# A change to a kernel

A Trainium2 kernel in Tile. Each change is traced through the code before it is run; then its result is given, and at the end why.

## The inputs

From the reference program:

~~~python
D_MODEL = 1024
BATCH = 1
SEQ = 1024
DEPTH = 1
EPS = 1e-6
NEG_INF = -1e30
Q_BLOCK = 128
MLA_HEADS = 8
MLA_NOPE = 64
MLA_ROPE = 32
MLA_V = 64
MLA_Q_RANK = 384
MLA_KV_RANK = 256
ROPE_THETA = 10000.0
NSA_HEADS = 8
NSA_KV_HEADS = 2
NSA_REP = NSA_HEADS // NSA_KV_HEADS
NSA_DH = 64
L_CMP = 32
D_CMP = 16
CMP_HID = 128
L_SEL = 64
N_SEL = 16
W_WIN = 512
D_MIX = MLA_HEADS * MLA_V + NSA_HEADS * NSA_DH
NSA_KV = NSA_KV_HEADS * NSA_DH
D_IN = MLA_Q_RANK + MLA_KV_RANK + MLA_ROPE + NSA_HEADS * NSA_DH + 6 * NSA_KV + 3 * NSA_HEADS
D_FF = 2816
CONV_W = 3
kernel_name = 'mla_nsa_hybrid_convffn'
_drawn_inputs = setup_inputs
def setup_inputs(seed: int = 0) -> dict:
    key = jax.random.key(seed)
    ks = jax.random.split(key, 20)
    f32 = jnp.float32
    L = DEPTH
    def nrm(k, shape, fan_in):
        return jax.random.normal(k, shape, f32) * (fan_in ** -0.5)
    def gain(k, shape):
        return 1.0 + 0.01 * jax.random.normal(k, shape, f32)
    return {
        'x': jax.random.normal(ks[0], (BATCH, SEQ, D_MODEL), f32),
        'attn_norm': gain(ks[1], (L, D_MODEL)),
        'w_in': nrm(ks[2], (L, D_MODEL, D_IN), D_MODEL),
        'q_norm': gain(ks[3], (L, MLA_Q_RANK)),
        'kv_norm': gain(ks[4], (L, MLA_KV_RANK)),
        'w_uq': nrm(ks[5], (L, MLA_Q_RANK, MLA_HEADS * (MLA_NOPE + MLA_ROPE)), MLA_Q_RANK),
        'w_ukv': nrm(ks[6], (L, MLA_KV_RANK, MLA_HEADS * (MLA_NOPE + MLA_V)), MLA_KV_RANK),
        'cmp_pos_k': 0.1 * jax.random.normal(ks[7], (L, L_CMP, NSA_DH), f32),
        'cmp_pos_v': 0.1 * jax.random.normal(ks[8], (L, L_CMP, NSA_DH), f32),
        'cmp_k_w1': nrm(ks[9], (L, L_CMP, NSA_DH, CMP_HID), L_CMP * NSA_DH),
        'cmp_k_w2': nrm(ks[10], (L, CMP_HID, NSA_DH), CMP_HID),
        'cmp_v_w1': nrm(ks[11], (L, L_CMP, NSA_DH, CMP_HID), L_CMP * NSA_DH),
        'cmp_v_w2': nrm(ks[12], (L, CMP_HID, NSA_DH), CMP_HID),
        'w_o': nrm(ks[13], (L, D_MIX, D_MODEL), D_MIX),
        'ffn_norm': gain(ks[14], (L, D_MODEL)),
        'w_up': nrm(ks[15], (L, D_MODEL, 2 * D_FF), D_MODEL),
        'conv_w': nrm(ks[16], (L, CONV_W, 2 * D_FF), CONV_W),
        'conv_b': 0.01 * jax.random.normal(ks[17], (L, 2 * D_FF), f32),
        'w_down': nrm(ks[18], (L, D_FF, D_MODEL), D_FF),
        'final_norm': gain(ks[19], (D_MODEL,)),
    }
def setup_inputs(seed=0):
    import zlib
    import numpy as np
    out = dict(_drawn_inputs(seed))
    spreads = {}
    factors = {'attn_norm': 8.0,
     'q_norm': 8.0,
     'kv_norm': 8.0,
     'cmp_pos_k': 8.0,
     'ffn_norm': 32.247,
     'conv_b': 32.195,
     'final_norm': 32.258,
     'cmp_pos_v': 8.0}
    for name, (base, spread) in spreads.items():
        noise = np.random.default_rng([zlib.crc32(name.encode()), seed]).standard_normal(out[name].shape)
        drawn = base * np.exp(spread * noise) if base else spread * noise
        out[name] = jnp.asarray(drawn.astype(out[name].dtype))
    for name, factor in factors.items():
        out[name] = (out[name] * factor).astype(out[name].dtype)
    return out
~~~

## The kernel

This version passes the check below. Lines that stand in the diff are not repeated here, as marked.

~~~python
from contextlib import ExitStack
import numpy as np
import concourse.bass as bass
import concourse.tile as tile
from concourse import mybir
from concourse._compat import with_exitstack
F32 = mybir.dt.float32
F32R = mybir.dt.float32r
AF = mybir.ActivationFunctionType
OP = mybir.AluOpType
AX = mybir.AxisListType.X
PSUM = bass.MemoryType.PSUM
DRAM = bass.MemoryType.DRAM
P = 128
T = 1024
DM = 1024
NQ = T // P
KD = DM // P
RANK_Q, RANK_KV = 384, 256
NF = 2816 // P
EPS = 1e-6
BIG = 1e30
TOP = 3e38
NCMP = 63
MLA_SCALE = 96 ** -0.5
SLOPES = [2.0 ** -(h + 1) for h in range(8)]
C_AN, C_QN, C_KVN, C_FN, C_ON = 0, 8, 11, 13, 21
C_CW, C_CB = 29, 29 + 3 * 2 * NF
C_PK = C_CB + 2 * NF
C_PV = C_PK + 32
# ... lines 31 to 38 stand in the diff
    sb = ctx.enter_context(tc.tile_pool(name="sb", bufs=1))
    ps = ctx.enter_context(tc.tile_pool(name="ps", bufs=1, space=PSUM))
    dr = ctx.enter_context(tc.tile_pool(name="dr", bufs=1, space=DRAM))
    uid = [0]
    def nm(s):
        uid[0] += 1
        return f"{s}{uid[0]}"
    def big(shape, dt=F32, name="s"):
        return sb.tile(shape, dt, name=nm(name), tag="s", bufs=NS)
    def half(shape, dt=F32, name="h"):
# ... lines 49 to 54 stand in the diff
        return ps.tile([P, 2, 512], F32, name=nm("A"), tag="A", bufs=2)
    def psB():
        return ps.tile([P, 512], F32, name=nm("B"), tag="B", bufs=4)
    mm = nc.tensor.matmul
    act = nc.scalar.activation
    dve = nc.vector
    pool = nc.gpsimd
    load = nc.sync.dma_start
    move = nc.sync.dma_start
    def f(t):
        return t.bitcast(F32)
    def sub(e, o, a, b):
        if e == "dve":
            dve.tensor_tensor(out=o, in0=a, in1=f(b), op=OP.subtract)
        else:
            pool.tensor_tensor(out=o, in0=a, in1=f(b), op=OP.subtract)
    def split(x, he="act", le="pool", new=big):
        hi, lo = new(list(x.shape), F32R, "hi"), new(list(x.shape), F32R, "lo")
        if he == "act":
            act(hi, x, AF.Copy)
        else:
            dve.tensor_copy(hi, x)
        sub(le, lo, x, hi)
        return hi, lo
    def split_g(x, g):
        hi, lo = big(list(x.shape), F32R, "hi"), big(list(x.shape), F32R, "lo")
        act(hi, x, AF.Copy, scale=g)
        dve.scalar_tensor_tensor(lo, x, g, f(hi), op0=OP.mult, op1=OP.subtract)
        return hi, lo
    prm = const([P, NPRM], name="prm")
    load(prm, io["prm"])
    ident = const([P, P], name="ident")
    load(ident, io["ident"])
    ones = const([P, P], name="ones")
    dve.memset(ones, 1.0)
    def col(c, n=1):
        return prm[:, c:c + n]
    def sumsq(acc, x, first):
        if first:
            act(acc, x, AF.Square)
            return
        s = big(list(x.shape), name="sq") if x.shape[-1] > 512 else half(list(x.shape), name="sq")
        act(s, x, AF.Square)
        pool.tensor_tensor(out=acc, in0=s, in1=acc, op=OP.add)
    def rms(rs, acc, n):
        nb = acc.shape[-1] // P
        cs = []
        for c in range(0, nb, 4):
            b = psB()
            for k in range(4):
                mm(b[:, k:k + 1], acc[:, (c + k) * P:(c + k + 1) * P], ones[:, 0:1], start=True, stop=True)
            v, t = small([P, 4], "rmv", 2), small([P, 4], "rmt", 2)
            r = small([P, 4], "rmr", 10)
            dve.tensor_scalar(v, b[:, :4], 1.0 / n, EPS, op0=OP.mult, op1=OP.add)
            act(t, v, AF.Sqrt)
            dve.reciprocal(r, t)
            dve.tensor_tensor(out=t, in0=r, in1=r, op=OP.mult)
            dve.tensor_tensor(out=t, in0=t, in1=v, op=OP.mult)
            dve.tensor_scalar(t, t, -0.5, 1.5, op0=OP.mult, op1=OP.add)
            dve.tensor_tensor(out=r, in0=r, in1=t, op=OP.mult)
            b = psB()
            for k in range(4):
                mm(b[:, k * P:(k + 1) * P], r[:, k:k + 1].to_broadcast([P, P]), ident, start=True, stop=True)
            dve.tensor_copy(rs[:, c * P:(c + 4) * P], b)
# ... lines 119 to 125 stand in the diff
    xh, xl = [], []
# ... lines 127 to 134 stand in the diff
        h, l = split_g(x, col(C_AN + k))
        xh.append(h)
        xl.append(l)
        sumsq(sq, x, k == 0)
    def mm3(outs, wh, wl, hs, ls, start, stop):
        n = len(outs)
        for c in range(n):
            mm(outs[c], wh, hs[c], start=start, stop=False)
            mm(outs[c], wh, ls[c], start=False, stop=False)
        for c in range(n):
            mm(outs[c], wl, hs[c], start=False, stop=stop)
# ... lines 146 to 152 stand in the diff
            dve.scalar_tensor_tensor(t[m, c * 512:(c + 1) * 512], outs[c], scale, rs[m, c * 512:(c + 1) * 512],
                                     op0=OP.mult, op1=OP.mult)
        return t
    groups = []
    for m in range(3):
        if m < 2:
            a = psA()
            groups.append([a[:, 0], a[:, 1]])
        else:
            groups.append([psB(), psB()])
    for k in range(KD):
        for m in range(3):
            wh, wl = first_w[m]
            mm3(groups[m], wh[:, k], wl[:, k], halves(xh[k]), halves(xl[k]), k == 0, k == KD - 1)
# ... lines 167 to 179 stand in the diff
    for c in range(2):
        s = slice(c * 512, (c + 1) * 512)
        dve.tensor_tensor(out=e1[0:24, s], in0=o[c][0:24], in1=rs_x[0:24, s], op=OP.mult)
# ... lines 183 to 205 stand in the diff
            rows = slice(64 * g, 64 * g + 64)
            for par in range(2):
                for j in range(2):
                    v = src[rows, :]
                    a = bass.AP(tensor=v.tensor, offset=v.offset + 16 * j + par, ap=[v.ap[0], [2, 8], [16, 63]])
                    pos = prm[rows, pos0 + 16 * par + 8 * j:pos0 + 16 * par + 8 * j + 8]
                    dve.tensor_tensor(out=bt[j][64 * par:64 * par + 64, :, g, :], in0=a,
                                      in1=pos[:, :, None].to_broadcast([64, 8, 63]), op=OP.add)
        b = psB()
# ... lines 215 to 221 stand in the diff
    vcb = const([P, P], name="vcb")
    pool.memset(kcb, 0.0)
    pool.memset(vcb, 0.0)
    hid, w2 = compress(kc_t, C_PK, "ck_w1", "ck_w2")
    b = psB()
    for g in range(2):
        mm(b[64 * g:64 * g + 64, :63], w2, hid[:, g], start=True, stop=True)
    for g in range(2):
        dve.tensor_copy(kcb[64 * g:64 * g + 64, 64 * g:64 * g + 63], b[64 * g:64 * g + 64, :63])
    hid, w2 = compress(vc_t, C_PV, "cv_w1", "cv_w2")
    b = psB()
    for g in range(2):
# ... lines 234 to 239 stand in the diff
            t = evac_scaled(dense_z(io["w_in"][m0 + i]), 1.0, rs_x, name=name)
            sumsq(acc, t, i == 0)
            ts.append(t)
        rs = big([P, T], name="rs" + name)
        rc = rms(rs, acc, rank)
# ... lines 245 to 250 stand in the diff
        return d
    def mask_into(d, op, lim):
        m = big(list(d.shape), name="m")
        pool.tensor_scalar(m, d, lim, BIG, op0=op, op1=OP.mult)
        pool.tensor_tensor(out=d, in0=d, in1=m, op=OP.add)
    d_sel = distance([P, T], [[-1, T]], T - P, "dsel", big)
    mask_into(d_sel, OP.is_lt, 0.0)
    d_win = distance([P, 640], [[-1, 640]], 512, "dwin", const)
    mask_into(d_win, OP.is_lt, 0.0)
    mask_into(d_win, OP.is_ge, 512.0)
    d_cmp = distance([P, NQ, 64], [[P, NQ], [-16, 64]], -31, "dcmp", const)
    mask_into(d_cmp, OP.is_lt, 0.0)
    ncopy = [0]
    def copy_out(o, b):
        ncopy[0] += 1
        if ncopy[0] % 2:
            act(o, b, AF.Copy)
        else:
            dve.tensor_copy(o, b)
    def soft_row(passes, n, d, scale, total):
        seg = 1 if n <= 512 else 2
        w = n // seg
        a = psA()
        for j, (lh, rh) in enumerate(passes):
            for s in range(seg):
                mm(a[:, s, :w], lh, rh[:, s * w:(s + 1) * w], start=j == 0, stop=j == len(passes) - 1)
        p = big([P, n], name="p")
        low = small([P, 1], "low", 8)
        dve.tensor_tensor_reduce(out=p.rearrange("p (a b) -> p a b", a=seg), in0=a[:, :seg, :w],
                                 in1=d.rearrange("p (a b) -> p a b", a=seg), scale=scale, scalar=TOP,
                                 op0=OP.add, op1=OP.min, accum_out=low)
        act(p, p, AF.Exp, bias=low, scale=-1.0, accum_out=total)
        return p
    class Unit:
        def __init__(self, rows, value, sink):
            self.rows, self.value, self.sink = rows, value, sink
            self.pt = {}
            self.nb = [r["n"] // P for r in rows]
        def scores(self, y):
            r = self.rows[y]
            r["p"] = soft_row(r["passes"], r["n"], r["d"], r["scale"], r["total"])
        def turn(self, y):
            x, z = divmod(y, 2)
            nb = self.nb[y]
            for q in range((nb + 3) // 4):
                n = min(4, nb - 4 * q)
                b = psB()
                for k in range(n):
                    nc.tensor.transpose(b[:, k * P:(k + 1) * P], self.rows[y]["p"][:, (4 * q + k) * P:(4 * q + k + 1) * P],
                                        ident)
                if (x, q) not in self.pt:
                    self.pt[x, q] = big([P, 4, 2, P], name="pt")
                copy_out(self.pt[x, q][:, :n, z, :], b[:, :n * P].rearrange("p (k c) -> p k c", k=n))
        def values(self):
            o = psB()
            last = max(self.nb)
            for k in range(last):
                for x in range(2):
                    z = 0 if k < self.nb[2 * x] else 1
# ... lines 310 to 317 stand in the diff
            u.turn(y)
            if y == 3:
                u.values()
        for item in units:
            if callable(item):
                todo.append(item)
                continue
            for y in range(4):
                item.scores(y)
                todo.append((item, y))
                while sum(not callable(t) for t in todo) > lag:
                    t = todo.pop(0)
# ... lines 330 to 367 stand in the diff
            low = small([P, 8], "lowc", 3)
            dve.tensor_reduce(out=low, in_=s, op=OP.min, axis=AX)
            pool.tensor_tensor(out=s, in0=s, in1=low[:, :, None].to_broadcast([P, 8, 64]), op=OP.subtract)
            pool.tensor_tensor(out=s, in0=s, in1=neg_slope[:, :, None].to_broadcast([P, 8, 64]), op=OP.mult)
            act(s, s, AF.Exp)
            dve.tensor_reduce(out=tot[:, 0:8].rearrange("p (g r) -> p r g", g=2), in_=s.rearrange("p (r g) n -> p r g n", r=4),
                              op=OP.add, axis=AX)
            b = psB()
            for r in range(4):
                nc.tensor.transpose(b[:, r * P:(r + 1) * P], s.rearrange("p (r g) n -> p r (g n)", r=4)[:, r], ident)
            t = half([P, 512], name="tc")
            copy_out(t, b)
            b = psB()
            mm(b, vcb, t, start=True, stop=True)
            copy_out(raw[0].rearrange("p r c -> p (r c)"), b)
        def rows(kd, d, kb, br, rp):
            n = (i + 1 - kb) * P
            out_ = []
# ... lines 386 to 392 stand in the diff
        def unit(kd, d, kb, br, rp, v0):
            def value(g, k):
                k += kb
                return vsw[k // 4][:, k % 4, v0 + 64 * g:v0 + 64 * g + 64]
            def sink(o):
                copy_out(raw[br][:, 2 * rp:2 * rp + 2, :].rearrange("p r c -> p (r c)"), o)
            return Unit(rows(kd, d, kb, br, rp), value, sink)
        def finish():
            b = psB()
            nc.tensor.transpose(b[:24, :P], tot, ident)
            r = small([24, P], "rn", 2)
            dve.tensor_tensor(out=r, in0=b[:24, :P], in1=e1[0:24, q], op=OP.mult)
            dve.reciprocal(r, r)
            if i == 0:
                dve.memset(r[0:8, 0:31], 0.0)
            scr = dr.tile([24, P], F32, name=nm("scr"))
            move(scr, r)
            acc = None
            for br in range(3):
                rb = half([P, 4, P], name="rb")
                for g in range(2):
                    move(rb[64 * g:64 * g + 64], bass.AP(tensor=scr.tensor, offset=scr.offset + (8 * br + 4 * g) * P,
                                                        ap=[[0, 64], [P, 4], [1, P]]))
                o = raw[br]
                pool.tensor_tensor(out=o, in0=o, in1=rb, op=OP.mult)
                if br:
                    pool.tensor_tensor(out=o, in0=o, in1=raw[br - 1], op=OP.add)
            move(spill_n[:, :, q], raw[2])
        kb = max(0, i - 4)
        us = [unit(ksd, d_sel, 0, 1, 0, 0), unit(ksd, d_sel, 0, 1, 1, 0),
              unit(kwd, d_win, kb, 2, 0, 128), unit(kwd, d_win, kb, 2, 1, 128)]
        return [us[0], compressed, us[1], us[2], us[3], finish]
# ... lines 425 to 522 stand in the diff
            rb = big([P, T], name="rbm")
            for a in range(2):
                move(rb[64 * a:64 * a + 64], bass.AP(tensor=scr.tensor, offset=scr.offset + a * T, ap=[[0, 64], [1, T]]))
# ... lines 526 to 543 stand in the diff
    for c in range(2):
        s = slice(c * 512, (c + 1) * 512)
        sq = half([P, 512], name="sq2")
        x2 = []
# ... lines 548 to 558 stand in the diff
            sumsq(sq, x, m == 0)
            x2.append(x)
        rs = half([P, 512], name="rs2")
        rms(rs, sq, DM)
        for m in range(KD):
            x = x2[m]
            dve.scalar_tensor_tensor(x, x, col(C_FN + m), rs, op0=OP.mult, op1=OP.mult)
            act(nh[m][:, s], x, AF.Copy)
            pool.tensor_tensor(out=nl[m][:, s], in0=x, in1=f(nh[m])[:, s], op=OP.subtract)
    hid_t = []
    def conv(a, m, o):
        a = a.rearrange("p a b -> p (a b)")
        w = [col(C_CW + j * 2 * NF + m) for j in range(3)]
        act(o, a, AF.Identity, bias=col(C_CB + m), scale=w[2])
        dve.scalar_tensor_tensor(o[:, 1:], a[:, :T - 1], w[1], o[:, 1:], op0=OP.mult, op1=OP.add)
        dve.scalar_tensor_tensor(o[:, 2:], a[:, :T - 2], w[0], o[:, 2:], op0=OP.mult, op1=OP.add)
# ... lines 575 to 581 stand in the diff
                for k in range(KD):
                    mm(a[:, c], wh[:, k], nh[k][:, s], start=k == 0, stop=False)
                    mm(a[:, c], wh[:, k], nl[k][:, s], start=False, stop=False)
                    mm(a[:, c], wl[:, k], nh[k][:, s], start=False, stop=k == KD - 1)
            o = big([P, T], name="hc")
            conv(a, j * NF + m, o)
            if j == 0:
# ... lines 589 to 603 stand in the diff
                mm(acc[m], wh[:, ms], al, start=False, stop=False)
                mm(acc[m], wl[:, ms], ah, start=False, stop=k == NF - 1)
# ... lines 606 to 612 stand in the diff
            hs.append(x)
        rs = half([P, 512], name="rs3")
        rms(rs, sq, DM)
        for m in range(KD):
            dve.scalar_tensor_tensor(hs[m], hs[m], col(C_ON + m), rs, op0=OP.mult, op1=OP.mult)
            move(out[m * P:(m + 1) * P, s], hs[m])
def layout(inputs):
    a = {k: np.asarray(v) for k, v in inputs.items()}
    f4 = np.float32
    def cols(v):
        return np.asarray(v, f4).reshape(-1, P).T
    d = {}
    d["xT"] = a["x"][0].T
    w = a["w_in"][0]
    offs = np.cumsum([0, 384, 256, 32, 512] + [128] * 6 + [24])
    cq, ckv, kr, qn, kc, vc, ks, vs, kw, vw, gt = [np.arange(offs[i], offs[i + 1]) for i in range(11)]
    tiles = [kc, vc, ks, kw]
    tiles += [np.concatenate([qn[64 * r:64 * r + 64], qn[64 * (4 + r):64 * (4 + r) + 64]]) for r in range(4)]
    tiles += [cq[128 * i:128 * i + 128] for i in range(3)] + [ckv[128 * i:128 * i + 128] for i in range(2)]
    def ktiles(m):
        return m.reshape(-1, P, m.shape[1]).transpose(1, 0, 2)
    d["w_in"] = np.stack([ktiles(w[:, t]) for t in tiles])
    gates = gt.reshape(8, 3).T.reshape(-1)
    gr = np.zeros((DM, 64), f4)
    gr[:, :24] = w[:, gates]
    gr[:, 32:] = w[:, kr]
    d["w_gr"] = ktiles(gr)
    d["w_v"] = ktiles(w[:, np.concatenate([vs, vw])])
    uq = a["w_uq"][0].reshape(RANK_Q, 8, 96)
    d["w_uq"] = np.concatenate([uq[:, :, :64].reshape(RANK_Q, 512), uq[:, :, 64:].reshape(RANK_Q, 256)], 1)
    ukv = a["w_ukv"][0].reshape(RANK_KV, 8, 128)
    d["w_ukv"] = np.concatenate([ukv[:, :, :64].reshape(RANK_KV, 512), ukv[:, :, 64:].reshape(RANK_KV, 512)], 1)
    for n in ("ck", "cv"):
        w1 = a[f"cmp_{n[1]}_w1"][0].reshape(16, 2, 64, 128)
        d[f"{n}_w1"] = w1.transpose(1, 2, 0, 3).reshape(P, 16, 128)
# ... lines 648 to 654 stand in the diff
    for c, n in ((C_AN, "attn_norm"), (C_QN, "q_norm"), (C_KVN, "kv_norm"), (C_FN, "ffn_norm"), (C_CB, "conv_b")):
        v = cols(a[n][0])
        prm[:, c:c + v.shape[1]] = v
    prm[:, C_ON:C_ON + KD] = cols(a["final_norm"])
    prm[:, C_CW:C_CB] = cols(a["conv_w"][0])
    for c, n in ((C_PK, "cmp_pos_k"), (C_PV, "cmp_pos_v")):
        v = a[n][0].reshape(16, 2, 64).transpose(2, 1, 0).reshape(64, 32)
        prm[:, c:c + 32] = np.concatenate([v, v])
    for r in range(4):
        prm[:64, C_QS + r] = -0.125 / SLOPES[r]
        prm[64:, C_QS + r] = -0.125 / SLOPES[4 + r]
        for g in range(2):
            prm[:, C_SL + 2 * r + g] = -SLOPES[4 * g + r]
    d["prm"] = prm
    d["ident"] = np.eye(P, dtype=f4)
    inv = f4(1.0) / f4(10000.0) ** (np.arange(0, 32, 2, dtype=f4) / f4(32))
    ang = np.arange(T, dtype=f4)[:, None] * inv[None, :]
    c, s = np.cos(ang).T, np.sin(ang).T
    d["rope"] = np.stack([np.tile(np.concatenate([c, c]), (4, 1)), np.tile(np.concatenate([-s, s]), (4, 1))], 1)
    return {k: np.ascontiguousarray(v, f4) for k, v in d.items()}
def kernel(**inputs):
    import concourse.bacc as bacc
    from concourse.bass_utils import run_bass_kernel_spmd
    arrays = layout(inputs)
    nc = bacc.Bacc("TRN2", target_bir_lowering=False, num_devices=1)
    io = {n: nc.dram_tensor(f"in_{n}", a.shape, F32, kind="ExternalInput").ap() for n, a in arrays.items()}
    out = nc.dram_tensor("out_t", (DM, T), F32, kind="ExternalOutput").ap()
    with tile.TileContext(nc) as tc:
        body(tc, io, out)
    r = run_bass_kernel_spmd(nc, [{f"in_{n}": a for n, a in arrays.items()}], core_ids=[0])
    return np.ascontiguousarray(r.results[0]["out_t"].T)[None]
~~~

## The check

Each version is built for the chip and then run in the instruction-level simulator with its race detector on. The run must end, and the outputs must be finite and agree with the reference within bounds. A version can fail by a data race, a semaphore race, a deadlock, NaN or inf, wrong values, a read of memory that it has not written, or a refusal by the build. The simulator fills memory that was never written with NaN and refuses most reads of bytes that still belong to an earlier tile. Tile gives a tile its slot at its first write; tiles of one tag take their slots in the order in which the code first writes them, while other ready work may be reordered; a deadlock over slots is found when the kernel is built.

## Change 1, to the kernel above

~~~diff
--- before.py
+++ after.py
@@ -31,8 +31,10 @@
 C_QS = C_PV + 32
 C_SL = C_QS + 4
 NPRM = C_SL + 8
-NS = 42
-NH = 12
+NS = 37
+NW = 3
+NT = 4
+NH = 10
 @with_exitstack
 def body(ctx: ExitStack, tc: tile.TileContext, io, out):
     nc = tc.nc
@@ -49,6 +51,8 @@
         return sb.tile(shape, dt, name=nm(name), tag="h", bufs=NH)
     def const(shape, dt=F32, name="c"):
         return sb.tile(shape, dt, name=name, bufs=1)
+    def wide(shape, dt=F32, name="wt"):
+        return sb.tile(shape, dt, name=nm(name), tag="wt", bufs=NT)
     def small(shape, tag, bufs, dt=F32):
         return sb.tile(shape, dt, name=nm(tag), tag=tag, bufs=bufs)
     def psA():
@@ -119,7 +123,7 @@
             cs += [r[:, k:k + 1] for k in range(4)]
         return cs
     def load_w(ap, shape):
-        w = big(shape, name="w")
+        w = sb.tile(shape, F32, name=nm("w"), tag="w", bufs=NW)
         load(w, ap)
         return w
     M_KC, M_VC, M_KS, M_KW, M_QN, M_CQ, M_CKV = 0, 1, 2, 3, 4, 8, 11
@@ -127,8 +131,7 @@
     sq = big([P, T], name="ssq")
     first_w = []
     for k in range(KD):
-        x = big([P, T], name="x")
-        load(x, io["xT"][k * P:(k + 1) * P])
+        x = load_w(io["xT"][k * P:(k + 1) * P], [P, T])
         if k == 0:
             for m in range(3):
                 first_w.append(split(load_w(io["w_in"][m], [P, KD, P]), le="pool" if m % 2 else "dve"))
@@ -146,7 +149,6 @@
     def halves(t):
         return [t[:, 0:512], t[:, 512:1024]]
     rs_x = big([P, T], name="rsx")
-    evs = {}
     def evac_scaled(outs, scale, rs, m=slice(0, P), name="z"):
         t = big([P, T], name=name)
         for c in range(2):
@@ -167,13 +169,16 @@
     rc_x = rms(rs_x, sq, DM)
     kc_t, vc_t, ks_t = [evac_scaled(groups[m], 1.0, rs_x) for m in range(3)]
     def dense_z(ap, mw=P, le="pool"):
-        wh, wl = split(load_w(ap, [P, KD, mw]), le=le)
+        wh, wl = split(load_w(ap, [P, KD, mw]), le=le, new=wide)
         a = psA()
         o = [a[:mw, 0], a[:mw, 1]]
         for k in range(KD):
             mm3(o, wh[:, k], wl[:, k], halves(xh[k]), halves(xl[k]), k == 0, k == KD - 1)
         return o
     kw_t = evac_scaled(dense_z(io["w_in"][M_KW]), 1.0, rs_x)
+    ksw_d = dr.tile([2, P, T], F32, name="kswd")
+    move(ksw_d[0], ks_t)
+    move(ksw_d[1], kw_t)
     o = dense_z(io["w_gr"], 64)
     e1 = big([P, T], name="gate")
     kr = big([P, T], name="kr")
@@ -183,23 +188,13 @@
         dve.tensor_tensor(out=kr[0:32, s], in0=o[c][32:64], in1=rs_x[32:64, s], op=OP.mult)
     act(e1[0:24], e1[0:24], AF.Exp, scale=-1.0)
     dve.tensor_scalar(e1[0:24], e1[0:24], 1.0, None, op0=OP.add)
-    qn_t = []
+    qn_d = dr.tile([P, 4, T], F32, name="qnd")
     for r in range(4):
-        qn_t.append(evac_scaled(dense_z(io["w_in"][M_QN + r]), col(C_QS + r), rs_x))
-    vsw = [big([P, 4, 256], name="vsw") for _ in range(2)]
-    wv = [split(load_w(io["w_v"][:, 4 * j:4 * j + 4], [P, 4, 256])) for j in range(2)]
-    for i in range(NQ):
-        b = psB()
-        s = slice(i * P, (i + 1) * P)
-        for k in range(KD):
-            vh, vl = wv[k // 4][0][:, k % 4], wv[k // 4][1][:, k % 4]
-            mm(b[:, :256], xh[k][:, s], vh, start=k == 0, stop=False)
-            mm(b[:, :256], xh[k][:, s], vl, start=False, stop=False)
-            mm(b[:, :256], xl[k][:, s], vh, start=False, stop=k == KD - 1)
-        act(vsw[i // 4][:, i % 4], b[:, :256], AF.Copy, scale=rc_x[i])
+        t = evac_scaled(dense_z(io["w_in"][M_QN + r]), col(C_QS + r), rs_x)
+        move(qn_d[:, r], t)
     def compress(src, pos0, w1n, w2n):
         w1 = [load_w(io[w1n][:, 8 * j:8 * j + 8], [P, 8, P]) for j in range(2)]
-        w2 = small([P, 64], "w2", 2)
+        w2 = half([P, 64], name="w2")
         load(w2, io[w2n])
         bt = [big([P, 8, 2, 63], name="bt") for _ in range(2)]
         for g in range(2):
@@ -215,7 +210,7 @@
         for j in range(16):
             mm(b[:, :126], w1[j // 8][:, j % 8], bt[j // 8][:, j % 8].rearrange("p g n -> p (g n)"),
                start=j == 0, stop=j == 15)
-        hid = small([P, 2, 63], "hid", 2)
+        hid = half([P, 2, 63], name="hid")
         act(hid.rearrange("p g n -> p (g n)"), b[:, :126], AF.Gelu_apprx_tanh)
         return hid, w2
     kcb = const([P, P], name="kcb")
@@ -234,6 +229,17 @@
         mm(b[64 * g:64 * g + 63, :64], hid[:, g], w2, start=True, stop=True)
     for g in range(2):
         dve.tensor_copy(vcb[64 * g:64 * g + 63, 64 * g:64 * g + 64], b[64 * g:64 * g + 63, :64])
+    vsw = [big([P, 4, 256], name="vsw") for _ in range(2)]
+    wv = [split(load_w(io["w_v"][:, 4 * j:4 * j + 4], [P, 4, 256])) for j in range(2)]
+    for i in range(NQ):
+        b = psB()
+        s = slice(i * P, (i + 1) * P)
+        for k in range(KD):
+            vh, vl = wv[k // 4][0][:, k % 4], wv[k // 4][1][:, k % 4]
+            mm(b[:, :256], xh[k][:, s], vh, start=k == 0, stop=False)
+            mm(b[:, :256], xh[k][:, s], vl, start=False, stop=False)
+            mm(b[:, :256], xl[k][:, s], vh, start=False, stop=k == KD - 1)
+        act(vsw[i // 4][:, i % 4], b[:, :256], AF.Copy, scale=rc_x[i])
     def latent(m0, n, gain, rank, name):
         ts, acc = [], big([P, T], name="acc")
         for i in range(n):
@@ -245,6 +251,54 @@
         return [split_g(t, col(gain + i)) for i, t in enumerate(ts)], rs, rc
     cq, rs_q, _ = latent(M_CQ, 3, C_QN, RANK_Q, "cq")
     ckv, rs_kv, rc_kv = latent(M_CKV, 2, C_KVN, RANK_KV, "ckv")
+    rope = [load_w(io["rope"][:, j], [P, T]) for j in range(2)]
+    def rotate(t, n):
+        w = big([P, T], name="sw")
+        dve.stream_shuffle(out=w[:n], in_=t[:n], mask=[(j + 16) % 32 for j in range(32)])
+        pool.tensor_tensor(out=t[:n], in0=t[:n], in1=rope[0][:n], op=OP.mult)
+        pool.tensor_tensor(out=w[:n], in0=w[:n], in1=rope[1][:n], op=OP.mult)
+        pool.tensor_tensor(out=t[:n], in0=t[:n], in1=w[:n], op=OP.add)
+    def split_rows(t, n):
+        h, l = big([P, T], F32R, "hi"), big([P, T], F32R, "lo")
+        act(h[:n], t[:n], AF.Copy)
+        dve.tensor_tensor(out=l[:n], in0=t[:n], in1=f(h)[:n], op=OP.subtract)
+        return h, l
+    def proj(w, m, xs, rs, scale, name):
+        a = psA()
+        o = [a[:, 0], a[:, 1]]
+        for k in range(len(xs)):
+            mm3(o, w[k][0][:, m * P:(m + 1) * P], w[k][1][:, m * P:(m + 1) * P], halves(xs[k][0]), halves(xs[k][1]),
+                k == 0, k == len(xs) - 1)
+        return evac_scaled(o, scale, rs, name=name)
+    q_d = dr.tile([8, 2, 96, T], F32, name="qd")
+    k_d = dr.tile([8, 2, 64, T], F32, name="kd")
+    kr_d = dr.tile([2, 32, T], F32, name="krd")
+    wuq = [split(load_w(io["w_uq"][k * P:(k + 1) * P], [P, 768]), le="dve") for k in range(3)]
+    wukv = [split(load_w(io["w_ukv"][k * P:(k + 1) * P], [P, 1024]), le="dve") for k in range(2)]
+    rotate(kr, 32)
+    for j, t in enumerate(split_rows(kr, 32)):
+        move(kr_d[j], f(t)[0:32])
+    for m in range(2):
+        t = proj(wuq, 4 + m, cq, rs_q, -MLA_SCALE, "qr")
+        rotate(t, P)
+        for j, t in enumerate(split_rows(t, P)):
+            for h in range(4):
+                move(q_d[4 * m + h, j, 64:96, :], f(t)[32 * h:32 * h + 32])
+    for m in range(4):
+        for w, xs, rs, sc, dst in ((wuq, cq, rs_q, -MLA_SCALE, q_d), (wukv, ckv, rs_kv, 1.0, k_d)):
+            t = proj(w, m, xs, rs, sc, "qk")
+            for j, t in enumerate(split_rows(t, P)):
+                for a in range(2):
+                    move(dst[2 * m + a, j, 0:64, :], f(t)[64 * a:64 * a + 64])
+    vm = [big([P, 2, 512], name="v") for _ in range(4)]
+    for i in range(NQ):
+        b = psB()
+        s = slice(i * P, (i + 1) * P)
+        for k in range(2):
+            mm(b, ckv[k][0][:, s], wukv[k][0][:, 512:1024], start=k == 0, stop=False)
+            mm(b, ckv[k][0][:, s], wukv[k][1][:, 512:1024], start=False, stop=False)
+            mm(b, ckv[k][1][:, s], wukv[k][0][:, 512:1024], start=False, stop=k == 1)
+        act(vm[i // 2][:, i % 2], b, AF.Copy, scale=rc_kv[i])
     def distance(shape, pattern, base, name, new):
         d = new(shape, name=name)
         pool.iota(d, pattern=pattern, base=base, channel_multiplier=1, allow_small_or_imprecise_dtypes=True)
@@ -310,8 +364,7 @@
                     mm(o[64 * x:64 * x + 64, z * P:2 * P], self.value(x, k), self.pt[x, k // 4][:, k % 4, z:, :],
                        start=k == 0, stop=k == last - 1, skip_group_check=True)
             self.sink(o[:, :2 * P])
-    queue = []
-    def run(units, lag=2, extra=None):
+    def run(units, lag=2):
         todo = []
         def step(t):
             u, y = t
@@ -330,38 +383,31 @@
                     t() if callable(t) else step(t)
         for t in todo:
             t() if callable(t) else step(t)
-    def dup(t):
-        h, l = split(t)
+    def dup(src):
         r = []
         for g in range(2):
-            two = []
-            for s in (h, l):
-                d = big([P, T], F32R, "kd")
-                for q in range(2):
-                    move(f(d)[64 * q:64 * q + 64], f(s)[64 * g:64 * g + 64])
-                two.append(d)
-            r.append(two)
+            t = sb.tile([P, T], F32, name=nm("kw"), tag="w", bufs=NW)
+            for q in range(2):
+                load(t[64 * q:64 * q + 64], src[64 * g:64 * g + 64])
+            r.append(split(t))
         return r
-    ksd = dup(ks_t)
-    kwd = dup(kw_t)
-    qs = [None] * 8
-    for r in range(4):
-        h, l = split(qn_t[r])
-        for g in range(2):
-            t = big([P, T], F32R, "qs")
-            move(f(t)[0:64], f(h)[64 * g:64 * g + 64])
-            move(f(t)[64:128], f(l)[64 * g:64 * g + 64])
-            qs[4 * g + r] = t
+    ksd, kwd = dup(ksw_d[0]), dup(ksw_d[1])
     spill_n = dr.tile([P, 4, T], F32, name="spill_n")
     neg_slope = col(C_SL, 8)
     def nsa_tile(i):
         q = slice(i * P, (i + 1) * P)
         tot = small([P, 24], "tot", 3)
         raw = [half([P, 4, P], name="raw") for _ in range(3)]
+        qn = load_w(qn_d[:, :, q], [P, 4, P])
+        qs = wide([P, 2, 4, P], F32R, "qs")
+        for g in range(2):
+            a, b = slice(64 * g, 64 * g + 64), slice(64 - 64 * g, 128 - 64 * g)
+            act(qs[a, g], qn[a], AF.Copy)
+            dve.tensor_tensor(out=qs[b, g], in0=qn[a], in1=f(qs)[a, g], op=OP.subtract)
         def compressed():
             b = psB()
             for r in range(4):
-                mm(b[:, r * P:(r + 1) * P], qn_t[r][:, q], kcb, start=True, stop=True)
+                mm(b[:, r * P:(r + 1) * P], qn[:, r], kcb, start=True, stop=True)
             s = half([P, 8, 64], name="sc")
             dve.tensor_tensor(out=s, in0=b.rearrange("p (h n) -> p h n", h=8),
                               in1=d_cmp[:, i:i + 1, :].to_broadcast([P, 8, 64]), op=OP.add)
@@ -386,7 +432,7 @@
             for g in range(2):
                 for r in (2 * rp, 2 * rp + 1):
                     h = 4 * g + r
-                    lh = qs[h][:, q]
+                    lh = qs[:, g, r]
                     out_.append(dict(passes=[(lh, kd[g][j][:, kb * P:]) for j in range(2)], n=n, d=d[:, d.shape[1] - n:],
                                      scale=SLOPES[h], total=tot[:, 8 * br + h:8 * br + h + 1]))
             return out_
@@ -425,98 +471,43 @@
     seq = []
     for i in range(NQ):
         seq += nsa_tile(i)
-    run(seq)
-    rope = [big([P, T], name="rope") for _ in range(2)]
-    for j in range(2):
-        load(rope[j], io["rope"][:, j])
-    def rotate(t, n):
-        w = big([P, T], name="sw")
-        dve.stream_shuffle(out=w[:n], in_=t[:n], mask=[(j + 16) % 32 for j in range(32)])
-        pool.tensor_tensor(out=t[:n], in0=t[:n], in1=rope[0][:n], op=OP.mult)
-        pool.tensor_tensor(out=w[:n], in0=w[:n], in1=rope[1][:n], op=OP.mult)
-        pool.tensor_tensor(out=t[:n], in0=t[:n], in1=w[:n], op=OP.add)
-    def split_rows(t, n):
-        h, l = big([P, T], F32R, "hi"), big([P, T], F32R, "lo")
-        act(h[:n], t[:n], AF.Copy)
-        dve.tensor_tensor(out=l[:n], in0=t[:n], in1=f(h)[:n], op=OP.subtract)
-        return h, l
-    rotate(kr, 32)
-    krs = split_rows(kr, 32)
     d_mla = big([P, T], name="dmla")
     pool.iota(d_mla, pattern=[[-1, T]], base=T - P, channel_multiplier=1, allow_small_or_imprecise_dtypes=True)
     pool.tensor_scalar(d_mla, d_mla, 0.0, BIG, op0=OP.is_lt, op1=OP.mult)
     spill_m = dr.tile([4, P, T], F32, name="spill_m")
-    def proj(w, xs, rs, scale, name):
-        a = psA()
-        o = [a[:, 0], a[:, 1]]
-        for k in range(len(xs)):
-            mm3(o, w[k][0], w[k][1], halves(xs[k][0]), halves(xs[k][1]), k == 0, k == len(xs) - 1)
-        return evac_scaled(o, scale, rs, name=name)
-    def piece(src, k0, c0, n):
-        w = half([P, n], name="wp")
-        load(w, src[k0 * P:(k0 + 1) * P, c0:c0 + n])
-        return split(w, new=half)
-    def q_rope(hh):
-        w = [piece(io["w_uq"], k, 512 + hh * P, P) for k in range(3)]
-        t = proj(w, cq, rs_q, -MLA_SCALE, "qr")
-        rotate(t, P)
-        return split_rows(t, P)
-    def values(hh):
-        v = [big([P, 4, 256], name="v") for _ in range(2)]
-        w = [piece(io["w_ukv"], k, 512 + hh * 256, 256) for k in range(2)]
-        for i in range(NQ):
-            b = psB()
-            s = slice(i * P, (i + 1) * P)
-            for k in range(2):
-                mm(b[:, :256], ckv[k][0][:, s], w[k][0], start=k == 0, stop=False)
-                mm(b[:, :256], ckv[k][0][:, s], w[k][1], start=False, stop=False)
-                mm(b[:, :256], ckv[k][1][:, s], w[k][0], start=False, stop=k == 1)
-            act(v[i // 4][:, i % 4], b[:, :256], AF.Copy, scale=rc_kv[i])
-        return v
-    def heads(p, qr):
-        qk = []
-        for src, n, xs, rs, sc, rot in ((io["w_uq"], 3, cq, rs_q, -MLA_SCALE, qr),
-                                        (io["w_ukv"], 2, ckv, rs_kv, 1.0, krs)):
-            w = [piece(src, k, p * P, P) for k in range(n)]
-            t = proj(w, xs, rs, sc, "qk")
-            parts = split(t, le="dve")
-            hs = []
-            for a in range(2):
-                two = []
-                for j in range(2):
-                    d = big([P, T], F32R, "qk")
-                    move(f(d)[0:64], f(parts[j])[64 * a:64 * a + 64])
-                    r0 = 32 * (2 * (p % 2) + a) if n == 3 else 0
-                    move(f(d)[64:96], f(rot[j])[r0:r0 + 32])
-                    two.append(d)
-                hs.append(two)
-            qk.append(hs)
-        return qk
-    def mla_pair(p, qk, v):
+    def mla_pair(p):
         tot = small([P, 2, NQ], "totm", 2)
         raw = big([P, T], name="rawm")
-        (qa, qb), (ka, kb) = qk
-        qq, kk = (qa, qb), (ka, kb)
-        def unit(j):
+        kk = []
+        for a in range(2):
+            two = [big([P, T], F32R, "kk") for _ in range(2)]
+            for j in range(2):
+                move(f(two[j])[0:64], k_d[2 * p + a, j])
+                move(f(two[j])[64:96], kr_d[j])
+            kk.append(two)
+        def unit(u):
+            qt = wide([P, 2, 2, 2, P], F32R, "qt")
             rows = []
             for a in range(2):
+                for j in range(2):
+                    move(f(qt)[0:96, a, j].rearrange("p a b -> p (a b)"), q_d[2 * p + a, j, :, 2 * u * P:(2 * u + 2) * P])
                 for z in range(2):
-                    i = 2 * j + z
-                    q = slice(i * P, (i + 1) * P)
-                    (qh, ql), (kh, kl) = qq[a], kk[a]
+                    i = 2 * u + z
+                    qh, ql = qt[0:96, a, 0, z], qt[0:96, a, 1, z]
+                    kh, kl = kk[a]
                     n = (i + 1) * P
-                    rows.append(dict(passes=[(qh[0:96, q], kh[0:96]), (qh[0:96, q], kl[0:96]), (ql[0:96, q], kh[0:96])],
+                    rows.append(dict(passes=[(qh, kh[0:96]), (qh, kl[0:96]), (ql, kh[0:96])],
                                      n=n, d=d_mla[:, T - n:], scale=1.0, total=tot[:, a, i:i + 1]))
             def value(a, k):
-                c = (2 * (p % 2) + a) * 64
-                return v[k // 4][:, k % 4, c:c + 64]
+                c = (2 * p + a) * 64
+                return vm[k // 2][:, k % 2, c:c + 64]
             def sink(o):
-                copy_out(raw[:, 2 * j * P:(2 * j + 2) * P], o)
+                copy_out(raw[:, 2 * u * P:(2 * u + 2) * P], o)
             return Unit(rows, value, sink)
         def finish():
             b = psB()
             nc.tensor.transpose(b[:16, :P], tot.rearrange("p a i -> p (a i)"), ident)
-            r = small([16, P], "rm", 2)
+            r = small([16, P], "rn", 2)
             dve.reciprocal(r, b[:16, :P])
             scr = dr.tile([16, P], F32, name=nm("scm"))
             move(scr, r)
@@ -526,18 +517,13 @@
             pool.tensor_tensor(out=raw, in0=raw, in1=rb, op=OP.mult)
             move(spill_m[p], raw)
         return [unit(j) for j in range(4)] + [finish]
-    qr = v = None
-    seq = []
     for p in range(4):
-        if p % 2 == 0:
-            qr, v = q_rope(p // 2), values(p // 2)
-        run(mla_pair(p, heads(p, qr), v))
+        seq += mla_pair(p)
+    run(seq)
     x2_d = dr.tile([KD, P, T], F32, name="x2d")
-    wo, ot = [], []
+    ot = []
     for k in range(KD):
-        wo.append(split(load_w(io["w_o"][k * P:(k + 1) * P], [P, DM])))
-        t = big([P, T], name="ot")
-        load(t, spill_n[:, k - 4] if k >= 4 else spill_m[k])
+        t = load_w(spill_n[:, k - 4] if k >= 4 else spill_m[k], [P, T])
         ot.append(split(t, le="dve"))
     nh = [big([P, T], F32R, "nh") for _ in range(KD)]
     nl = [big([P, T], F32R, "nl") for _ in range(KD)]
@@ -548,11 +534,14 @@
         for m in range(KD):
             b = psB()
             ms = slice(m * P, (m + 1) * P)
+            wh, wl = split(load_w(io["w_o"][m], [P, KD, P]), new=wide)
             for k in range(KD):
-                mm(b, wo[k][0][:, ms], ot[k][0][:, s], start=k == 0, stop=False)
-                mm(b, wo[k][0][:, ms], ot[k][1][:, s], start=False, stop=False)
-                mm(b, wo[k][1][:, ms], ot[k][0][:, s], start=False, stop=k == KD - 1)
-            x = half([P, 512], name="x2")
+                mm(b, wh[:, k], ot[k][0][:, s], start=k == 0, stop=False)
+                mm(b, wh[:, k], ot[k][1][:, s], start=False, stop=False)
+                mm(b, wl[:, k], ot[k][0][:, s], start=False, stop=k == KD - 1)
+            if m % 2 == 0:
+                pair = big([P, 2, 512], name="x2")
+            x = pair[:, m % 2]
             load(x, io["xT"][ms, s])
             dve.tensor_tensor(out=x, in0=b, in1=x, op=OP.add)
             move(x2_d[m][:, s], x)
@@ -575,7 +564,7 @@
     for m in range(NF):
         pair = []
         for j in (0, 1):
-            wh, wl = split(load_w(io["w_up"][j * NF + m], [P, KD, P]))
+            wh, wl = split(load_w(io["w_up"][j * NF + m], [P, KD, P]), new=wide)
             a = psA()
             for c in range(2):
                 s = slice(c * 512, (c + 1) * 512)
@@ -589,15 +578,21 @@
                 act(o, o, AF.Silu)
             pair.append(o)
         g, u = pair
-        pool.tensor_tensor(out=g, in0=g, in1=u, op=OP.mult)
-        hid_t.append(g)
+        if m >= NF - 5:
+            hs = [half([P, 512], name="hid") for _ in range(2)]
+        else:
+            hs = halves(big([P, T], name="hid"))
+        for c in range(2):
+            s = slice(c * 512, (c + 1) * 512)
+            pool.tensor_tensor(out=hs[c], in0=g[:, s], in1=u[:, s], op=OP.mult)
+        hid_t.append(hs)
     for c in range(2):
         s = slice(c * 512, (c + 1) * 512)
         acc = [psA(), psA()]
         acc = [acc[0][:, 0], acc[0][:, 1], acc[1][:, 0], acc[1][:, 1]] + [psB() for _ in range(4)]
         for k in range(NF):
-            wh, wl = split(load_w(io["w_down"][k * P:(k + 1) * P], [P, DM]))
-            ah, al = split(hid_t[k][:, s], le="dve", new=half)
+            wh, wl = split(load_w(io["w_down"][k * P:(k + 1) * P], [P, DM]), new=wide)
+            ah, al = split(hid_t[k][c], le="dve", new=half)
             for m in range(KD):
                 ms = slice(m * P, (m + 1) * P)
                 mm(acc[m], wh[:, ms], ah, start=k == 0, stop=False)
@@ -606,7 +601,9 @@
         sq = half([P, 512], name="sq3")
         hs = []
         for m in range(KD):
-            x = half([P, 512], name="x3")
+            if m % 2 == 0:
+                pair = big([P, 2, 512], name="x3")
+            x = pair[:, m % 2]
             load(x, x2_d[m][:, s])
             dve.tensor_tensor(out=x, in0=acc[m], in1=x, op=OP.add)
             sumsq(sq, x, m == 0)
@@ -648,7 +645,8 @@
         d[f"{n}_w2"] = a[f"cmp_{n[1]}_w2"][0]
     wo = a["w_o"][0]
     nsa = wo[512:].reshape(8, 64, DM)
-    d["w_o"] = np.concatenate([wo[:512]] + [nsa[[r, 4 + r]].reshape(P, DM) for r in range(4)])
+    wo = np.concatenate([wo[:512]] + [nsa[[r, 4 + r]].reshape(P, DM) for r in range(4)])
+    d["w_o"] = np.stack([ktiles(wo[:, P * m:P * m + P]) for m in range(KD)])
     d["w_up"] = np.stack([ktiles(a["w_up"][0][:, P * m:P * m + P]) for m in range(2 * NF)])
     d["w_down"] = a["w_down"][0]
     prm = np.zeros((P, NPRM), f4)
~~~

### Trace

1. Hunks in order.
- Constants: tag "s" goes from 42 slots to 37, "h" from 12 to 10; new tags "w" (3) and "wt" (4).
- `wide` is added on "wt"; `load_w` and the x loads go to "w".
- `dense_z` splits into `wide`; `ks_t`, `kw_t` go to `ksw_d`, the scaled queries to `qn_d`, both DRAM.
- `vsw` moves below `compress`; `w2`, `hid` become half tiles.
- All MLA projections move ahead of attention and spill to `q_d`, `k_d`, `kr_d`; `vm` holds all values in four big tiles.
- `dup` reloads from DRAM, then splits.
- `nsa_tile` loads `qn` ("w") and builds `qs` ("wt").
- `mla_pair` loads `kk` ("s") and `qt` ("wt"); NSA and MLA items share one `run(seq)`.
- `w_o` is re-laid per output block; x2, x3 become pairs in big tiles; the last five `hid` rows sit in half tiles.

2. Space. Tagged slots: 37·4096 + 3·4096 + 4·4096 + 10·2048 = 200704 bytes. Constants: prm 1124 padded to 1152, four of 512, d_win 2560, d_cmp 2048, together 7808. `rn` is 1024. The other smalls, at 32-byte padding, are 64+64+320+256+288+96+128 = 1216. The sum is 210752. The Trainium skill's SBUF page leaves about 208 KiB, so about 2,100 bytes remain. Reading the padding as 128 bytes per partition would go over; 32 bytes on 128 partitions is the likelier reading, so space probably closes.

3. Early tags. Does "w" with 3 slots stall at k=0? x0 holds one; the weights m=0,1,2 pass through the other two, each freed by its own split. It moves on. `rope` then holds two of three until the last `rotate`; the five wuq/wukv loads pass singly through the third, each freed by its split. No cycle. Peak "s" in the second `latent`: xh/xl 16, rs_x, e1, kr, vsw 2, cq 6, rs_q make 28; ts 2, acc, temporary, rs make 33; four split outputs make 37 at worst, with acc and temporaries released before that.

4. Indices of the spills. `proj(wuq, 4 + m, ...)` at m=1 takes columns 640:768, the end of 768. `q_d[4 * m + h, j, 64:96]` takes rows 32h of head 4m+h, matching the removed `r0 = 32 * (2 * (p % 2) + a)`. `vm[k // 2][:, k % 2, c:c + 64]` with c=(2p+a)·64 covers 512 columns, and `wukv` columns 512:1024 are written in that order. Every DRAM tile has its write in code before its read, so Tile orders them. Correct.

5. `qs`: for g=1, a=64:128, b=0:64. `act(qs[a, g], qn[a])` writes the high half, then the DVE subtract reads qn[a] and qs[a,g], both starting in one quadrant, and writes rows 0:64. All 128 rows of `lh = qs[:, g, r]` are written, and `dup` places group g in both halves of the keys. The contraction gives (hi+lo)·k. Legal and right.

6. What is written before `run(seq)`? `seq += nsa_tile(i)` runs the bodies for i=0..7 at once, so eight `qn` and eight `qs` writes precede every score. Does qn3 hang at three slots? It waits for `compressed` of tile 0, which is later in code but may run while that load waits; of the `qn` tiles it needs only qn0. qs4 waits likewise for tile 0's scores. These alone need not cycle.

7. `mla_pair(p)` also runs its body at the call: `two = [big([P, T], F32R, "kk") for _ in range(2)]` followed by `move(f(two[j])[0:64], k_d[2 * p + a, j])`. For p=0..3 that is 4·4 = 16 first writes in "s", all before the first `p` of `run`. They are released only by MLA scores, which come after every NSA item.
Others live through NSA attention: e1 1, vsw 2, vm 4, d_sel 1, ksd 4, kwd 4, d_mla 1, total 17. With kk, 33. Four of 37 slots remain for `p` and `pt`.

8. Can four serve a unit? Lag 2 gives the first-write order p0, p1, p2, pt(0,0), p3, p0', pt(1,0), p1' when nb ≤ 4. At tile 0: p0, p1, p2, pt00 fill four; turning p0 and p1 frees them for p3 and p0'. p2's transposes into PSUM finish before pt10's first write (`copy_out`), so pt10 takes p2's slot. p3 can be turned early for p1'. Narrow, but it advances.

9. Tile i=4, unit 0: n=640, nb=5, so `range((nb + 3) // 4)` is two and there are four pt tiles, all held until `u.values()` at y=3. Order: p0, p1, p2, pt00, pt01, p3, p0', pt10, pt11, p1'.
- p0, p1, p2, pt00 take four; p0's second transpose frees p0 for pt01.
- p1 turned: p3 enters. p2 transposed into two B banks: p0' enters. Live: p3, p0', pt00, pt01.
- pt10 needs a slot: p3 must be fully transposed, into two more B banks. pt10 enters; the q=0 banks of p2 and p3 drain.
- pt11 needs a slot. Live: pt00, pt01, pt10, p0'. The three pt wait for `values`, which needs pt11. Only p0' could leave.

10. Could p0' be turned early through PSUM, as p3 was? Tag B has `bufs=4`. Banks with p2's and p3's q=1 blocks are held, since both copies go to pt11. In B order `o = psB()` of `values` comes next: its first matmuls may take a third bank, but its group cannot end without pt11. One bank remains. `compressed` may pass through it, but p0' (unit 1, also nb=5) needs two, and its q=0 copy targets a pt' that stands behind pt11 and p1' in "s". So p0' cannot be released: five banks would be needed and four exist. This is a cycle on every schedule: pt11 waits for p0', p0' for a B bank, the bank for pt11. If instead waiting writes were not overtaken, steps 6 and 8 would lock sooner.

11. Remaining places, briefly. `w_o` as ktiles matches `wh[:, k]` against `ot[k]`. The x2/x3 pairs write each half before reading it. Five `hid` rows of two halves need all ten "h" slots, while `split(..., new=half)` in the down projection also draws on "h". With c=0, rows 17 to 21 free their first halves only at their own splits, k = 17 to 21, and no second half until c=1, so `ah, al` for k=0 would face ten held slots if all ten were first-written before it. That is a second likely lock in the same class, met later.

12. Weighing: operands, indices and DRAM order come out right, and space fits narrowly. The certain fault is slot exhaustion in "s": the eagerly loaded `kk` leaves four slots where a five-block unit needs more, and the `hid` half tiles repeat it. The forecast is a deadlock over slots, found at build time.

Verdict before the run: it deadlocks (chance of passing: 6 in 100).

### Result

The version deadlocked.

~~~text
DeadlockException: Deadlock detected!
Tile hi1937_9732 (needed by I-9734, InstActivation from kernel.py::78) is waiting for a slot of tag 'wt' of pool 'sb' (bufs=4); all of that tag's slots are held by hi1927_9664, hi1932_9698, lo1928_9665, lo1933_9699.
Tile w1951_9832 (needed by I-9833, InstDMACopy from kernel.py::127) is waiting for a slot of tag 'w' of pool 'sb' (bufs=3); all of that tag's slots are held by w1936_9730, w1941_9764, w1946_9798.
Tile hi1929_9668 (needed by I-9670, InstActivation from kernel.py::78) is waiting for a slot of tag 'h' of pool 'sb' (bufs=10); all of that tag's slots are held by hid1870_9160, hid1871_9161, hid1882_9283, hid1883_9284, hid1894_9406, hid1895_9407, hid1906_9529, hid1907_9530, hid1918_9652, hid1919_9653.
If the tiles on a line above must be live at the same time, raise bufs= for their tag or give some of them another tag.
  line 680, in kernel: with tile.TileContext(nc) as tc:
~~~

## Trying a fix

Step 11 found it: `hid1870` to `hid1919` are the ten halves of the last five rows, and `hi1929` is k=0's `ah`, waiting in "h". The `wt` and `w` lines are weights queued behind it. `ah, al` need another tag; "s" has room once `nh, nl` end.

~~~diff
--- before.py
+++ after.py
@@ -593,5 +593,5 @@
         for k in range(NF):
             wh, wl = split(load_w(io["w_down"][k * P:(k + 1) * P], [P, DM]), new=wide)
-            ah, al = split(hid_t[k][c], le="dve", new=half)
+            ah, al = split(hid_t[k][c], le="dve")
             for m in range(KD):
                 ms = slice(m * P, (m + 1) * P)
~~~

In the down projection "s" holds 17 `hid` tiles, leaving 20 of 37 slots for `ah, al` and the four x3 pairs. Five "h" halves end with c=0's splits, before `sq3`, `sq` and `rs3` need slots. No tag grows, so space is unchanged. The message shows only the down projection blocked, which argues against the cycle of steps 7 to 10. The remaining risk is a race or wrong values that the deadlock hid. Chance of passing: 82 in 100.

The patched version passed the check.

The pass confirms that `ah, al` in "s" removes the lock in "h" and that the later tiles find their slots; the patched version was not run on a chip. It cures the fault and keeps the ten `hid` halves. Its cost is that `ah` and `al`, 2048 bytes each, now take 4096-byte slots of "s"; the pool itself does not grow. Raising `NH` instead would not do: by step 2's roughly 2,100 spare bytes only one more half fits, and the pair needs two.

## Why change 1 failed

A tag's slots serve only `bufs` live tiles, and its first writes keep the code's order, by the message and the check's text. So when tiles hold every slot of a tag, a tile that must be written before any of them can be released cannot come from that tag. Here the c=0 halves are released only by the splits of k = 17 to 21 and the others only in c=1, and the `ah` tiles of all those splits stand behind k=0's `ah` in "h". Before the change, `hid_t.append(g)` kept all rows in "s", and "h" had 12 slots and held no such long-lived rows, so `new=half` was safe there.

On a chip. The build stops while the instructions are being ordered, so no program exists and nothing reaches a chip.

The trace in hindsight. The forecast was right, but by a wrong main cause. Steps 7 to 10 blamed `kk` and "s"; step 11 named the real lock and put it second.

Step 9, "The three pt wait for `values`, which needs pt11", is false. `values` reads `self.pt[x, k // 4]` with k in the outer loop, so its matmuls for k = 0 to 3 need only pt00 and pt10. They can run in the bank that step 10 grants to `o`, and they release both tiles before pt11 is needed. Step 9's "Only p0' could leave" and step 10's "So p0' cannot be released" are false for the same reason.

Step 10, "This is a cycle on every schedule", is therefore false: the build got past attention to the down projection, no "s" line is in the message, and the patched version keeps `kk`, `pt` and 37 slots.

Step 12, "The certain fault is slot exhaustion in "s"", is false: the tag is "h". Step 11's ten halves and its k=0 are correct. The pass settles step 2's space doubt. Step 6 counts eight `qs` but leaves out the sixteen `qt` that also precede `run(seq)` in "wt".

To carry over. When long-lived tiles are moved into a small tag, compare their count with `bufs`, then look for any later tile of that tag that must be written before the first of them is released.
